# A change to a kernel

A Trainium2 kernel in raw Bass. Each change is traced through the code before it is run; then its result is given, and at the end why.

## The inputs

From the reference program:

~~~python
D_MODEL = 1024
BATCH = 1
SEQ = 256
DEPTH = 2
CHUNK = 64
N_META = 16
N_PAD = CHUNK - N_META
N_MIXERS = 2
RMS_EPS = 1e-6
L2_EPS = 1e-6
GDN_QK_HEADS = 8
GDN_V_HEADS = 16
GDN_HEAD_DIM = 128
GDN_CONV = 4
GDN_KEY_DIM = GDN_QK_HEADS * GDN_HEAD_DIM
GDN_VAL_DIM = GDN_V_HEADS * GDN_HEAD_DIM
GDN_QKV_DIM = 2 * GDN_KEY_DIM + GDN_VAL_DIM
GDN_IN = GDN_QKV_DIM + GDN_VAL_DIM + 2 * GDN_V_HEADS
ML_HEADS = 4
ML_QK_DIM = 128
ML_V_DIM = 256
ML_GATE_CAP = 15.0
ML_QK_TOT = ML_HEADS * ML_QK_DIM
ML_V_TOT = ML_HEADS * ML_V_DIM
ML_IN = 2 * ML_QK_TOT + 2 * ML_V_TOT + 2 * ML_HEADS
FFN_DIM = 2816
FFN_CONV = 3
N_GDN_LAYERS = (DEPTH + 1) // 2
N_ML_LAYERS = DEPTH // 2
DEPTH_2 = 1
MEM_LEN = 256
CHUNK_2 = 128
SG_GROUPS = 8
SG_GROUP_DIM = 64
SG_WIDTH = SG_GROUPS * SG_GROUP_DIM
MLA_HEADS = 8
MLA_NOPE = 64
MLA_ROPE = 32
MLA_V = 64
MLA_QK = MLA_NOPE + MLA_ROPE
MLA_Q_RANK = 384
MLA_KV_RANK = 256
MLA_WIDTH = MLA_HEADS * MLA_V
MEM_HEADS = 4
MEM_HEAD_DIM = 128
N_BRANCH = 3
def setup_inputs(seed=0):
    out = dict(first_inputs(seed))
    for name, value in second_inputs(seed + 1).items():
        if name != "x":
            out[name + "_2"] = value
    return out
def setup_inputs(seed=0):
    import zlib
    import numpy as np
    out = dict(_drawn_inputs(seed))
    spreads = {}
    factors = {'ffn_conv_b': 4.093,
     'ffn1_norm_2': 5.904,
     'mix_norm_2': 5.487,
     'b_gate_2': 8.0,
     'sg_ln_g_2': 22.352,
     'sg_ln_b_2': 47.763,
     'sg_b_2': 3.609,
     'mla_cq_norm_2': 8.0,
     'mla_ckv_norm_2': 8.0,
     'mla_q_norm_2': 8.0,
     'mla_k_norm_2': 8.0,
     'mem_norm_2': 8.0,
     'mem_q_norm_2': 8.0,
     'mem_k_norm_2': 8.0,
     'ffn2_norm_2': 6.057}
    for name, (base, spread) in spreads.items():
        noise = np.random.default_rng([zlib.crc32(name.encode()), seed]).standard_normal(out[name].shape)
        drawn = base * np.exp(spread * noise) if base else spread * noise
        out[name] = __import__('jax').numpy.asarray(drawn.astype(out[name].dtype))
    for name, factor in factors.items():
        out[name] = (out[name] * factor).astype(out[name].dtype)
    return out
~~~

## The kernel

This version passes the check below. Parts that the changes do not touch are left out, as marked.

~~~python
from contextlib import ExitStack
import numpy as np
import concourse.bass as bass
from concourse import mybir
F32 = mybir.dt.float32
F32R = mybir.dt.float32r
I32 = mybir.dt.int32
ALU = mybir.AluOpType
ACT = mybir.ActivationFunctionType
AX_X = mybir.AxisListType.X
P = 128
D = 1024
DB = D // P
SEQ = 256
META = 16
T = META + SEQ
TILES = [(0, META), (META, P), (META + P, P)]
# ... lines 18 to 20 left out
ML_H = 4
MLA_H, NOPE, ROPE, QK = 8, 64, 32, 96
MEM_H = 4
EPS = 1e-6
# ... lines 25 to 34 left out
A_STEP = 384
A_AT = 17408
# ... lines 37 to 55 left out
        self.name, self.slabs, self.parts, self.per_product, self.blocks, self.split = name, slabs, parts, per_product, blocks, split
# ... lines 57 to 59 left out
    out, slab, product, part = {}, 0, 0, 0
    for args in PHASES:
        ph = Phase(*args)
        ph.slab0, ph.product0, ph.part0 = slab, product, part
# ... lines 64 to 66 left out
        ph.end = product
# ... lines 68 to 70 left out
        ph = out[name]
        ph.word0 = word
# ... lines 73 to 75 left out
SLAB_OF = [ph for ph in PLAN.values() for _ in range(ph.slabs)]
# ... lines 77 to 79 left out
    ph = SLAB_OF[n]
    return ph.part0 + (n - ph.slab0 + 1) * ph.parts
CONST_COLS, PARAM_COLS = {}, {}
def columns(table, sizes):
    at = 0
    for name, n in sizes:
        table[name] = (at, n)
# ... lines 87 to 102 left out
    def sem(self, name):
        if name not in self.sems:
            self.sems[name] = self.make_sem(name)
        return self.sems[name]
    def begin(self, name):
        self.pos[name] = 0
    def inc(self, ins, name, step=None):
        self.pos[name] = self.pos.get(name, 0) + 1
        if step is not None:
            key = (name, step)
            assert self.seen.get(key, self.pos[name]) == self.pos[name], key
            self.seen[key] = self.pos[name]
        self.seen[name] = max(self.seen.get(name, 0), self.pos[name])
        return ins.then_inc(self.sem(name), 1)
    def value(self, name, step, turn=0):
        per = self.counts.get(name, 1)
        at = per if step == "last" else self.counts.get((name, step), 1)
# ... lines 120 to 122 left out
    def at(self, name, step="last", turn=0):
        return self.sem(name), self.value(name, step, turn)
    def own(self, eng, name, turn=0):
        n = self.pos.get(name, 0)
        if n > 0:
            eng.wait_ge(self.sem(name), n if isinstance(turn, int) and turn == 0 else turn * self.counts.get(name, 1) + n)
def program(nc, x_t, meta_t, mem_t, positions, stream, consts, params, sg_w_t, sg_bias, out_t, counts):
    with ExitStack() as ctx:
# ... lines 131 to 135 left out
        S = Steps(make_sem, counts)
        def sb(name, shape, dt=F32):
# ... lines 138 to 150 left out
        with nc.sbuf_tensor("work_r", [P, WORK], F32R) as t:
            work_r = t
        work = sb("work", [P, WORK])
        ps = [ctx.enter_context(nc.psum_tensor(f"bank{i}", [P, 512], F32))[:, :] for i in range(8)]
        def cn(name, lo=0, n=None):
            at, size = CONST_COLS[name]
            return Cn[:, at + lo:at + lo + (size if n is None else n)]
        def pm(name, col=0):
            at, _ = PARAM_COLS[name]
            return Pm[:, at + col:at + col + 1]
        def area(at, *shape, of=None):
            n = int(np.prod(shape))
            v = (work if of is None else of)[:, at:at + n]
            if len(shape) == 2:
                v = v.rearrange("p (a b) -> p a b", b=shape[1])
            if len(shape) == 3:
                v = v.rearrange("p (a b c) -> p a b c", b=shape[1], c=shape[2])
            return v
        ident, ones = cn("ident"), cn("ones")
# ... lines 170 to 192 left out
        def split_slab(eng, which, s, ph=None, i=None):
# ... lines 194 to 210 left out
        def each_product(eng, name, size, body, table=None, turns=None, split=None, late=None, lag=0, between=None,
# ... lines 212 to 225 left out
            def ahead(j, i):
                n = ph.slab0 + j
                s = SPLIT_AT[n] + SPLIT_SLOTS
                if s < len(SPLITS) and SPLITS[s] - SLOTS <= n and not (name == "gdn_qkv" and s > SPLIT_AT[ph.slab0] + ph.slabs - 1):
                    split_slab(eng, split, s, ph, i)
                    if i is None:
                        assert prepared[split] == s
                        prepared[split] += 1
            def unit(j, i, per_turn_, end=None):
# ... lines 235 to 241 left out
                if split and not (begin == "split" and per_turn_ == 0 and j == ph.parts - 1):
                    lo, hi = j * size * ph.per_product, (j + 1) * size * ph.per_product
                    slabs = range(lo // ph.parts, hi // ph.parts)
                    if begin == "split" and j == 0:
                        ahead(0, None)
                    for slab in slabs if end is None else slabs[:-1]:
                        ahead(slab, None if per_turn_ == 0 else i)
                if not body_first:
# ... lines 250 to 256 stand in the diff
            done = lag
            if turns >= 2:
# ... lines 259 to 263 left out
                done += turns * per_turn
                if split:
# ... lines 266 to 272 stand in the diff
        def stream_pe(pe, name, x, n, between=None, lead=0, after_block=None, after_lead=None):
            ph = PLAN[name]
            kb = ph.blocks // ph.parts
            def slab(j, i, looped):
# ... lines 277 to 334 left out
        A_HI, A_LO = (area(A_AT + i * DB * A_STEP, DB, A_STEP, of=work_r) for i in range(2))
        A2_HI, A2_LO = (area(A2_AT + i * DB * SEQ, DB, SEQ, of=work_r) for i in range(2))
        STEPS = 8
        def split_act(act, use, src, hi, blocks, n, ready=None):
            S.begin("x_hi")
            per = blocks // STEPS
            for i in range(STEPS):
                if ready is not None:
                    ready(per * i + per - 1)
                k = slice(per * i, per * i + per)
                S.inc(act.activation(hi[:, k, 0:n], src[:, k, 0:n], ACT.Copy), "x_hi", i)
        def split_dve(dve, use, src, hi, lo, blocks, n):
            S.begin("x_lo")
            per = blocks // STEPS
            for i in range(STEPS):
                k = slice(per * i, per * i + per)
                dve.wait_ge(*S.at("x_hi", i, use))
                S.inc(dve.tensor_tensor(lo[:, k, 0:n], src[:, k, 0:n], hi[:, k, 0:n].bitcast(F32), ALU.subtract), "x_lo", i)
        def split_input(pe, hi, lo, n, arrive=None):
            seen = set()
            def x(m, k):
                if arrive is not None and k not in seen:
                    seen.add(k)
                    arrive(k)
                return hi[:, k, 0:n], lo[:, k, 0:n]
            return x
        def by_step(pe, use, per=1):
            return lambda k: pe.wait_ge(*S.at("x_lo", k // per, use)) if k % per == 0 else None
        gain = lambda name, base=0: (lambda k: pm(name, base + k))
        stat = {"norm": ps[4], "pre": ps[4], "cq": ps[6], "ckv": ps[7], "mem": ps[7]}
# ... lines 365 to 368 left out
        def square(act, k, src, n, kind="norm"):
# ... lines 370 to 372 left out
        def norm_act(act, use, src, blocks, n, width, ready=None, kind="norm", table=True):
# ... lines 374 to 397 left out
        def norm_pe(pe, use, blocks, n, kind="norm"):
# ... lines 399 to 403 left out
        def input_sum_pe(pe, use, k, n=SEQ):
            pe.wait_ge(*S.at("pre_act", f"sq{k}", use))
            mm = pe.matmul(stat["pre"][:, 0:n], ones, sq[:, k, 0:n], start=(k == 0), stop=(k == DB - 1))
            if k == DB - 1:
                S.begin("pre_pe")
                S.inc(mm, "pre_pe", "sums")
        def norm_dve(dve, use, n, src, gain, dst, blocks, add=None, kind="norm", after=None):
# ... lines 411 to 416 left out
            for k in range(blocks + (1 if after is None else 2)):
# ... lines 418 to 420 left out
                if add is not None and 1 <= k <= blocks:
                    dve.wait_ge(*S.at(f"{kind}_dve", f"k{k - 1}", use))
# ... lines 423 to 425 left out
        rrow = sb("rrow", [HV, 2, T])
        def rown_squares(act, squares):
            for src, dst in squares:
                act.activation(dst, src, ACT.Square).then_inc(S.sem("rown_squares"), 1)
        def rown_act(act, use, squares, n, rows, scale, eps, table=True):
            S.begin("rown_act")
            rown_squares(act, squares)
            if table:
                act.preload_act_table(ACT.Sqrt)
# ... lines 435 to 455 stand in the diff
        raw_c = area(8704, 4, T + 3)
# ... lines 457 to 474 left out
        def tile4(v):
            return v.rearrange("p (a b) -> p a b", b=P)
# ... lines 477 to 493 left out
        raw = [area(f_at + i * 2 * (T + 2), 2, T + 2) for i in range(2)]
# ... lines 495 to 497 left out
        mlT = area(0, 24, T)
        v_tok = area(6528, 3, 8, P)
        bc2 = area(9600, 2, ML_H, T)
# ... lines 501 to 516 stand in the diff
            return bass.AP(ap_tensor.tensor, offset, [[0, P], *[list(d) for d in dims]])
        PSA, PSB, PSC, PSD = ps[4], ps[5], ps[6], ps[7]
# ... lines 519 to 525 stand in the diff
# ... lines 526 to 571 left out
        at, n = PARAM_COLS["gdn_conv"]
# ... lines 573 to 663 left out
                inc(dve.tensor_copy(St0[:, 4 * b:4 * b + 4, :], tile4(ps[b])), "S" if b else None)
# ... lines 665 to 680 left out
                inc(act.activation(St0[:, 4 * b:4 * b + 4, :], tile4(ps[b]), ACT.Copy), "S" if b == 3 else None)
# ... lines 682 to 781 left out
        def group_dve(dve, g, last):
# ... lines 783 to 802 left out
            for l in range(1, L1):
                for c in CHUNKS:
                    B = buf[c]
# ... lines 806 to 829 left out
            inc(dve.tensor_tensor(St2, St2, tile4(bank(1, 3)), ALU.add), "S")
        def group_act(act, g, last):
# ... lines 832 to 834 left out
            for c in CHUNKS:
                B = buf[c]
# ... lines 837 to 864 left out
        def group_pe(pe, g):
# ... lines 866 to 890 left out
            for l in range(1, L1):
                for c in CHUNKS:
                    B = buf[c]
# ... lines 894 to 901 left out
                for c in CHUNKS:
                    B = buf[c]
# ... lines 904 to 1007 left out
        def conv_up_act(act, layer):
            taps, bias = ffn_params(layer)
            def project(un):
# ... lines 1011 to 1013 left out
                for m in range(2):
                    un.was_read(act, m)
                    S.inc(act.activation(y_gu[p2][:, m, :], raw[p2][:, m, 2:T + 2], ACT.Identity, bias=bias[:, un.u, m:m + 1],
                                         scale=taps[:, un.u, m, 2:3]), "up_tap", m)
            def silu(un):
                S.begin("up_act")
# ... lines 1020 to 1026 stand in the diff
                p2 = un.j % 2
# ... lines 1028 to 1032 left out
            def late(un):
                p2 = un.j % 2
                S.begin("up_dve")
                for t in range(2):
                    if t:
                        S.own(dve, "up_dve", un.u + FB * layer + 2)
                    for m in range(2):
                        if t == 0:
                            dve.wait_ge(*S.at("up_tap", m, turn=un.u + FB * layer + 2))
# ... lines 1042 to 1048 stand in the diff
                pool.wait_ge(*S.at("up_act", turn=un.u + 22 * layer + 2))
# ... lines 1050 to 1058 left out
        def ml_rows_act(act):
            inc = lambda ins, step=None: S.inc(ins, "mlr_act", step)
            act.wait_ge(*S.at("mlr_dve", "raw"))
            inc(act.activation(mrow[M_Y], mrow[M_Y], ACT.Tanh, scale=1.0 / 15.0))
            inc(act.activation(mrow[M_LI], mrow[M_LI], ACT.Tanh, scale=1.0 / 15.0), "tanh")
            S.own(act, "mlr_act")
            inc(act.activation(mrow[M_E], mrow[M_Y], ACT.Abs))
            S.own(act, "mlr_act")
            inc(act.activation(mrow[M_E], mrow[M_E], ACT.Exp, scale=-15.0))
            S.own(act, "mlr_act")
            inc(act.activation(mrow[M_E], mrow[M_E], ACT.Ln, bias=1.0), "ln")
        def ml_floor_act(act):
            inc = lambda ins, step=None: S.inc(ins, "mlr_act", step)
            act.wait_ge(*S.at("mlr_dve", "m"))
            inc(act.activation(mrow[M_EM], mrow[M_T], ACT.Exp, scale=-1.0), "em")
# ... lines 1074 to 1100 left out
        def ml_rows_pe(pe):
            pe.wait_ge(*S.at("mlr_dve", "c"))
# ... lines 1103 to 1112 stand in the diff
            pool.dma_start(scr_m[ML_H:2 * ML_H, :], mrow[M_EM]).then_inc(S.sem("ml_rows_out"), 16)
            pool.wait_ge(S.sem("ml_rows_out"), 32)
            pool.dma_start(bc2, on_all(scr_m, 0, (ML_H * T, 2), (T, ML_H), (1, T))).then_inc(S.sem("ml_rows_in"), 16)
        def ml_in_act(act):
            def body(un):
# ... lines 1118 to 1224 stand in the diff
        kmem = mix[:, :, :].rearrange("p a b -> p (a b)")[:, 0:1024].rearrange("p (a b) -> p a b", b=SEQ)
# ... lines 1226 to 1230 left out
        def mem_pool(pool):
            pool.wait_ge(*S.at("norm_add", 7, 3))
# ... lines 1233 to 1244 stand in the diff
                un.ready(act)
                un.free(act.activation(kmem[:, j, :], un.bank()[:, 0:SEQ], ACT.Copy))
# ... lines 1247 to 1261 left out
        def up_act(act, name):
            def body(un):
# ... lines 1264 to 1270 stand in the diff
                un.ready(dve, 0)
# ... lines 1272 to 1275 left out
            def late(un):
                S.begin("up_hid")
# ... lines 1278 to 1284 stand in the diff
                h = h2_new[:, un.j % 4, :]
# ... lines 1286 to 1300 left out
        def input_dve(dve, k, use, gain_of, n=SEQ):
# ... lines 1302 to 1307 left out
        def input_scale_dve(dve, use, n=SEQ):
# ... lines 1309 to 1319 left out
        def down_dve(dve, name, late=None):
# ... lines 1321 to 1357 left out
                un.ready(dve), un.free(dve.tensor_tensor(dst(un.j), un.bank()[:, 0:SEQ], scale2, ALU.mult))), turns=0, split="lo")
# ... lines 1359 to 1442 left out
        sq_q = area(u_at, 8, SEQ)
        sq_k = sq2[:, 0:2048].rearrange("p (a b) -> p a b", b=SEQ)
# ... lines 1445 to 1488 left out
                mm.then_inc(product_done, 1)
        def rot_pe(pe, i):
            if i == 0:
                pe.wait_ge(*S.at("mla_act", "q"))
                pe.wait_ge(*S.at("rown_act", "root", 3))
            if i == 4:
                pe.wait_ge(*S.at("mla_dve", "gained"))
            if i >= 2:
                pe.wait_ge(*S.at("mla_dve", f"rope{i - 2}"))
            S.inc(pe.matmul(ps[(7, 4)[i % 2]][0:QK, :], cn("rot")[0:QK, :], qk16[0:QK, 2 * i:2 * i + 2, :].rearrange("p a b -> p (a b)"),
# ... lines 1499 to 1511 left out
        def mla_v_act(act):
            act.wait_ge(*S.at("sg_dve", "y3"))
            for c in range(2):
                un = Unit(MV, 1, c, 0, 0)
                un.ready(act)
                un.free(act.activation(vtk[:, c, :], un.bank(), ACT.Copy))
        def mla_k_dve(dve):
            dve.wait_ge(*S.at("rown_act", "root", 3))
            for h in range(8):
                un = Unit(MK, 1, h, 0, 0)
                un.ready(dve)
                un.free(dve.tensor_tensor(qk16[0:QK, 8 + h, :], un.bank()[0:QK, 0:SEQ], cqT[0:QK, 3, :], ALU.add))
# ... lines 1524 to 1538 left out
        def heads_dve(dve):
            dve.wait_ge(S.sem("mla_rows_in"), 32)
            S.own(dve, "mla_dve")
            for i in (0, 4, 1, 5, 2, 6, 3, 7):
                x = qk16[0:QK, 2 * i:2 * i + 2, :]
# ... lines 1544 to 1550 stand in the diff
            pool.dma_start(sq_k, on_all(scr_q, 8 * SEQ, (SEQ, 8), (1, SEQ))).then_inc(S.sem("mla_rows_in"), 16)
        mem_sq = area(2048, 8, SEQ)
        def mem_rows_dve(dve):
# ... lines 1554 to 1556 left out
            for h in range(4):
                for x, gain, off in ((qmT, "mq_norm", 0), (kmem, "mk_norm", 4)):
                    S.inc(dve.scalar_tensor_tensor(out=x[:, h, :], in0=x[:, h, :], scalar=pm(gain), in1=mem_rows[:, off + h, :],
# ... lines 1560 to 1566 stand in the diff
            pool.dma_start(mem_rows, on_all(scr_c, 0, (SEQ, 8), (1, SEQ))).then_inc(S.sem("mem_rows_in"), 16)
# ... lines 1568 to 1574 left out
        def scores_pe(pe, h):
            causal, rows, part, q, k, v, _ = head(h)
            if h == 0:
                pe.wait_ge(*S.at("mla_dve", "heads"))
# ... lines 1579 to 1651 left out
            def between(j):
                scores_pe(pe, j)
                if j >= 1:
                    turn_pe(pe, j - 1)
                if j >= 2:
                    values_pe(pe, j - 2)
# ... lines 1658 to 1690 left out
            def between(j):
                softmax_dve(dve, j)
                if j == 9:
                    split_branch_dve(dve, 0)
# ... lines 1695 to 1740 left out
        def _(sp):
# ... lines 1742 to 1747 left out
            for n, ph in enumerate(SLAB_OF):
# ... lines 1749 to 1754 left out
                sp.dma_start(ring[:, n % SLOTS, 0:size],
                             stream[word:word + P * size].rearrange("(p c) -> p c", p=P)).then_inc(weights_in[n % SLOTS], 16)
# ... lines 1757 to 1760 left out
        def _(pool):
            pool.dma_start(hs[:, :, 0:META], meta_t.rearrange("(k p) t -> p k t", p=P)).then_inc(S.sem("meta_in"), 16)
# ... lines 1763 to 1766 left out
# ... lines 1767 to 1773 stand in the diff
# ... lines 1774 to 1784 left out
        def _(act):
# ... lines 1786 to 1801 left out
            split_act(act, 2, qkv[:, 16:32, :], O_HI, 16, T, ready=lambda k: act.wait_ge(*S.at("gate_dve", turn=k + 4)))
            evac_mix_act(act, "gdn_out", 1)
            for layer in range(2):
                if layer:
# ... lines 1806 to 1808 left out
# ... lines 1809 to 1817 stand in the diff
# ... lines 1818 to 1857 left out
# ... lines 1858 to 1867 stand in the diff
            gates_act(act)
            each_product(act, "branches", 3, nothing, split="hi")
            split_act(act, 9, merged, M_HI, 8, SEQ, ready=lambda k: act.wait_ge(*S.at("merge_pool", k)))
# ... lines 1871 to 1876 left out
        def _(dve):
# ... lines 1878 to 1917 left out
            for layer in range(2):
                if layer:
# ... lines 1920 to 1931 stand in the diff
# ... lines 1932 to 1960 left out
# ... lines 1961 to 1973 stand in the diff
# ... lines 1974 to 1984 left out
        def _(pe):
# ... lines 1986 to 1988 left out
            def gates_block(k):
# ... lines 1990 to 1998 left out
                pe.wait_ge(*S.at("x_lo", k, 4))
# ... lines 2000 to 2009 left out
            stream_pe(pe, "gdn_z", a_parts(1, T), T)
# ... lines 2011 to 2022 stand in the diff
# ... lines 2023 to 2037 left out
            stream_pe(pe, "in_qm", in_x, SEQ)
# ... lines 2039 to 2045 stand in the diff
            pe.wait_ge(*S.at("sg_act", "tok1"))
# ... lines 2047 to 2049 left out
            rot_pe(pe, 2)
# ... lines 2051 to 2057 stand in the diff
            rot_pe(pe, 6)
# ... lines 2059 to 2082 left out
        for at, src in places:
# ... lines 2084 to 2129 left out
        at, n = CONST_COLS[name]
# ... lines 2131 to 2150 left out
    row_of = np.zeros((P, 31))
# ... lines 2152 to 2165 left out
        at, n = PARAM_COLS[name]
# ... lines 2167 to 2180 left out
    for name, src in (("ffn1_norm", "ffn1_norm_2"), ("mix_norm", "mix_norm_2"), ("ffn2_norm", "ffn2_norm_2"), ("mem_norm", "mem_norm_2"),
                      ("b_gate", "b_gate_2"), ("sg_g", "sg_ln_g_2"), ("sg_b", "sg_ln_b_2"), ("cq_norm", "mla_cq_norm_2"),
                      ("ckv_norm", "mla_ckv_norm_2"), ("mq_norm", "mem_q_norm_2"), ("mk_norm", "mem_k_norm_2")):
# ... lines 2184 to 2212 left out
~~~

## The check

Each version is built for the chip and then run in the instruction-level simulator with its race detector on. The run must end, and the outputs must be finite and agree with the reference within bounds. A version can fail by a data race, a semaphore race, a deadlock, NaN or inf, wrong values, a read of memory that it has not written, or a refusal by the build. The simulator fills memory that was never written with NaN and refuses most reads of bytes that still belong to an earlier tile.

## Change 1, to the kernel above

~~~diff
--- before.py
+++ after.py
@@ -250,7 +250,11 @@
                     body(Unit(ph, size, j, i, per_turn_))
                 if end == "body":
                     ahead(slabs[-1], None)
-                if not split_last and late is not None and j >= lag:
+                if end == "late":
+                    for older in range(j - lag + (1 if split_last else 0), j + 1):
+                        late(Unit(ph, size, older, 0, 0))
+                    ahead(slabs[-1], None)
+                elif not split_last and late is not None and j >= lag:
                     late(Unit(ph, size, j - lag, i, per_turn_))
             for j in range(lag):
                 unit(j, 0, 0)
@@ -266,7 +270,7 @@
                     prepared[split] += turns * SLOTS
             for j in range(done, total):
                 unit(j, 0, 0, end if j == total - 1 else None)
-            for j in range(total - lag if late is not None else total, total):
+            for j in range(total - lag if late is not None and end != "late" else total, total):
                 late(Unit(ph, size, j, 0, 0))
         def nothing(unit):
             pass
@@ -435,21 +439,21 @@
             act.wait_ge(*S.at("rown_pe", "sums", use))
             if use:
                 act.wait_ge(*S.at("rown_dve", "rows", use - 1))
-            S.inc(act.activation(rrow[0:rows, 1, 0:n], ps[5 if use == 4 else 4][0:rows, 0:n], ACT.Sqrt, bias=eps[0:rows, :], scale=scale), "rown_act", "root")
+            S.inc(act.activation(rrow[0:rows, 1, 0:n], ps[5 if use == 3 else 4][0:rows, 0:n], ACT.Sqrt, bias=eps[0:rows, :], scale=scale), "rown_act", "root")
         def rown_dve(dve, use, n, rows):
             S.begin("rown_dve")
             dve.wait_ge(*S.at("rown_act", "root", use))
             S.inc(dve.reciprocal(rrow[0:rows, 0, 0:n], rrow[0:rows, 1, 0:n]), "rown_dve", "rows")
         def rown_pe(pe, use, sqr, blocks, per_row, n, rows):
             S.begin("rown_pe")
-            if use == 4:
+            if use == 3:
                 pe.wait_ge(*S.at("mla_act", "ksq"))
             else:
-                pe.wait_ge(S.sem("rown_squares"), (1, 2, 3, 5)[use])
+                pe.wait_ge(S.sem("rown_squares"), (1, 2, 4)[use])
             for k in range(blocks):
                 src = sqr(k)
                 h = k // per_row
-                mm = pe.matmul(ps[5 if use == 4 else 4][0:rows, 0:n], cn("row_of", 15 - h, rows)[0:src.shape[0], :], src,
+                mm = pe.matmul(ps[5 if use == 3 else 4][0:rows, 0:n], cn("row_of", 15 - h, rows)[0:src.shape[0], :], src,
                                start=(k == 0), stop=(k == blocks - 1))
             S.inc(mm, "rown_pe", "sums")
         qkv = area(0, 32, T)
@@ -501,16 +505,14 @@
         mrow = [work[0:ML_H, 11776 + i * T:11776 + (i + 1) * T] for i in range(9)]
         M_LI, M_Y, M_E, M_ONE, M_B, M_C, M_M, M_EM, M_T = range(9)
         mcol = sb("mcol", [P, 3, ML_H])
-        Wt = [[area(14300 + (3 * i + t) * T, T) for t in range(3)] for i in range(2)]
-        Pt = [[area(14300 + (6 + 3 * i + t) * T, T) for t in range(3)] for i in range(2)]
-        den = area(14300 + 12 * T, 2, T)
-        hT = area(14300 + 14 * T, 8, T)
-        mbc = area(9600, ML_H, T)
-        hsq = area(0, 8, T)
+        Wt = [[area(14300 + 656 * h + at, T - t0) for t0, at in ((0, 0), (META, T), (META + P, T + 2 * P))] for h in range(ML_H)]
+        num_sq = [area(11776 + 2 * T * i, 2, T) for i in range(2)]
+        den = [area(11776 + 4 * T + 2 * T * i, 2, T) for i in range(2)]
+        mrms = area(9600, ML_H, T)
+        hT = area(18108, 8, T)
         scratch = nc.dram_tensor("rows_scratch", (64, T), F32, kind="Internal").ap()
         scr_o = nc.dram_tensor("rows_scratch_o", (HV, T), F32, kind="Internal").ap()
         scr_m = nc.dram_tensor("rows_scratch_m", (2 * ML_H, T), F32, kind="Internal").ap()
-        scr_h = nc.dram_tensor("rows_scratch_h", (ML_H, T), F32, kind="Internal").ap()
         scr_q = nc.dram_tensor("rows_scratch_q", (16, SEQ), F32, kind="Internal").ap()
         scr_c = nc.dram_tensor("rows_scratch_c", (8, SEQ), F32, kind="Internal").ap()
         def on_all(ap_tensor, offset, *dims):
@@ -519,7 +521,7 @@
         def b4(v, c):
             return v.rearrange("p (a b) -> p a b", b=P)[:, :, 0:c]
         O_HI, O_LO = area(0, HV, T, of=work_r), area(8704 + 16 * T, HV, T, of=work_r)
-        ML_HI, ML_LO = area(0, DB, T, of=work_r), area(DB * T, DB, T, of=work_r)
+        ML_HI, ML_LO = area(DB * T, DB, T, of=work_r), area(18108 + DB * T, DB, T, of=work_r)
         BA = Unit(PLAN["gdn_ba"], 1, 0, 0, 0)
         def rows_act(act):
             BA.ready(act)
@@ -1020,7 +1022,7 @@
                 act.wait_ge(*S.at("up_dve", turn=un.u + FB * layer + 2))
                 act.wait_ge(*S.at("up_pool", turn=un.u + FB * layer))
                 S.inc(act.activation(silu_g[un.j % 2], y_gu[un.j % 2][:, 0, :], ACT.Silu), "up_act")
-            each_product(act, f"up{layer}", 2, project, ACT.Silu, split="hi", late=silu, lag=1)
+            each_product(act, f"up{layer}", 2, project, ACT.Silu, split="hi", late=silu, lag=1, end="late")
         def conv_up_dve(dve, layer):
             taps, bias = ffn_params(layer)
             def body(un):
@@ -1042,7 +1044,7 @@
                         y = y_gu[p2][:, m, :]
                         S.inc(dve.scalar_tensor_tensor(out=y, in0=raw[p2][:, m, t:t + T], scalar=taps[:, un.u, m, t:t + 1], in1=y,
                                                        op0=ALU.mult, op1=ALU.add), "up_dve")
-            each_product(dve, f"up{layer}", 2, body, split="lo", late=late, lag=1, split_last=True)
+            each_product(dve, f"up{layer}", 2, body, split="lo", late=late, lag=1, split_last=True, end="late")
         def conv_up_pool(pool, layer):
             def body(un):
                 S.begin("up_pool")
@@ -1103,10 +1105,23 @@
             for c, (t0, n) in enumerate(TILES):
                 mm = pe.transpose(PSB[0:n, c * ML_H:(c + 1) * ML_H], mrow[M_C][:, t0:t0 + n], ident[0:ML_H, 0:ML_H])
             S.inc(mm, "mlr_pe")
-        def ml_cols_dve(dve):
-            dve.wait_ge(*S.at("mlr_pe"))
-            for c, (t0, n) in enumerate(TILES):
-                S.inc(dve.tensor_copy(mcol[0:n, c, :], PSB[0:n, c * ML_H:(c + 1) * ML_H]), "mcol_dve")
+        def ml_distances(dve, heads):
+            inc = lambda ins, step=None: S.inc(ins, "mld_dve", step)
+            if 0 in heads:
+                dve.wait_ge(*S.at("mlr_pe"))
+                for c, (t0, n) in enumerate(TILES):
+                    inc(dve.tensor_copy(mcol[0:n, c, :], PSB[0:n, c * ML_H:(c + 1) * ML_H]))
+                dve.wait_ge(S.sem("ml_rows_in"), 16)
+            for h in heads:
+                for c, (t0, n) in enumerate(TILES):
+                    inc(dve.scalar_tensor_tensor(out=Wt[h][c][0:n, :], in0=bc2[0:n, 0, h, t0:T], scalar=-1.0,
+                                                 in1=cn("causal")[0:n, 0:T - t0], op0=ALU.mult, op1=ALU.add), f"D{h}" if c == 2 else None)
+        def ml_weights_act(act, heads):
+            for h in heads:
+                act.wait_ge(*S.at("mld_dve", f"D{h}"))
+                for c, (t0, n) in enumerate(TILES):
+                    w = Wt[h][c][0:n, :]
+                    S.inc(act.activation(w, w, ACT.Exp, bias=mcol[0:n, c, h:h + 1]), "mlw_act", f"W{h}" if c == 2 else None)
         def ml_pool(pool):
             pool.wait_ge(*S.at("mlr_act", "em"))
             pool.dma_start(scr_m[0:ML_H, :], mrow[M_M]).then_inc(S.sem("ml_rows_out"), 16)
@@ -1118,107 +1133,174 @@
                 if un.j >= 16:
                     un.was_read(act)
                     S.inc(act.activation(mlT[:, un.u, :], mlT[:, un.u, :], ACT.Sigmoid), "ml_sigmoid")
-            each_product(act, "ml_in", 1, body, turns=0, split="hi",
-                         between=lambda slab: ml_rows_act(act) if slab == 1 else ml_floor_act(act) if slab == 3 else None)
+            def between(slab):
+                if slab == 1:
+                    ml_rows_act(act)
+                if slab == 3:
+                    ml_floor_act(act)
+                if slab in (7, 8):
+                    ml_weights_act(act, (0, 1) if slab == 7 else (2, 3))
+                if slab == 11:
+                    ml_values_act(act, 0)
+                    ml_values_act(act, 1)
+            each_product(act, "ml_in", 1, body, turns=0, split="hi", between=between)
         def ml_in_dve(dve):
             def body(un):
                 un.ready(dve)
                 un.free(dve.tensor_tensor(mlT[:, un.u, :], un.bank()[:, 0:T], rs[:, 0, 0:T], ALU.mult))
-            each_product(dve, "ml_in", 1, body, turns=0, split="lo", between=lambda slab: ml_decay_dve(dve) if slab == 2 else None,
-                         begin="body")
+            def between(slab):
+                if slab == 2:
+                    ml_decay_dve(dve)
+                if slab in (6, 7):
+                    ml_distances(dve, (0, 1) if slab == 6 else (2, 3))
+            each_product(dve, "ml_in", 1, body, turns=0, split="lo", between=between, begin="body")
+        def ml_in_pe(pe, slab):
+            if slab == 5:
+                ml_rows_pe(pe)
+            if slab == 10:
+                ml_read(pe, 16)
+                ml_values_pe(pe, 0)
+                ml_values_pe(pe, 1)
+            if slab == 11:
+                ml_values_pe(pe, 2)
+        def ml_values_pe(pe, c):
+            t0, n = TILES[c]
+            if c == 2:
+                pe.wait_ge(*S.at("ml_act", "v0.1"))
+            for k in range(8):
+                mm = pe.transpose(ps[4 + 2 * (c % 2) + k // 4][0:n, (k % 4) * P:(k % 4 + 1) * P], mlT[:, 8 + k, t0:t0 + n], ident)
+                if k % 4 == 3:
+                    S.inc(mm, "ml_pe", f"v{c}.{k // 4}")
+        def ml_values_act(act, c):
+            t0, n = TILES[c]
+            for q in range(2):
+                act.wait_ge(*S.at("ml_pe", f"v{c}.{q}"))
+                S.inc(act.activation(v_tok[0:n, c, 4 * q:4 * q + 4, :], tile4(ps[4 + 2 * (c % 2) + q][0:n, :]), ACT.Copy), "ml_act", f"v{c}.{q}")
         def ml_read(eng, last):
             for j in range(last - 4, last):
                 Unit(PLAN["ml_in"], 1, j, 0, 0).was_read(eng)
+        def ml_bank(h, i):
+            return ps[4 * ((h + 1) % 2) + i]
         def ml_scores(h, c):
-            bank4 = ps[4 * (h % 2):4 * (h % 2) + 4]
-            return (bank4[3][:, 0:T], bank4[0][:, 0:2 * P], bank4[0][:, 2 * P:3 * P])[c]
+            return (ml_bank(h, 3)[:, 0:T], ml_bank(h, 0)[:, 0:2 * P], ml_bank(h, 0)[:, 2 * P:3 * P])[c]
         def ml_pe(pe):
             inc = lambda ins, step=None: S.inc(ins, "ml_pe", step)
-            ml_read(pe, 24)
-            for c, (t0, n) in enumerate(TILES):
-                for k in range(8):
-                    mm = pe.transpose(ps[4 + k // 4][0:n, (k % 4) * P:(k % 4 + 1) * P], mlT[:, 8 + k, t0:t0 + n], ident)
-                    if k % 4 == 3:
-                        inc(mm, f"v{c}.{k // 4}")
-                if c < 2:
-                    pe.wait_ge(*S.at("ml_act", f"v{c}.1"))
-            pe.wait_ge(*S.at("ml_act", "v2.1"))
             def scores(h):
                 if h >= 2:
-                    pe.wait_ge(*S.at("ml_dve", f"h{h - 2}"))
+                    pe.wait_ge(*S.at("ml_act", f"root{h - 2}"))
                 for c, (t0, n) in enumerate(TILES):
                     out = ml_scores(h, c)
                     inc(pe.matmul(out[0:n, :], mlT[:, 4 + h, t0:t0 + n], mlT[:, h, t0:T], start=True, stop=True), f"S{h}.{c}")
+            def numerators(h):
+                pe.wait_ge(*S.at("ml_dve", f"P{h}.2"))
+                if h >= 2:
+                    pe.wait_ge(*S.at("ml_act", f"raw{h - 2}"))
+                for c, (t0, n) in enumerate(TILES):
+                    weights, kw = Wt[h][c][0:n, :], dict(start=(c == 0), stop=(c == 2))
+                    pe.matmul(ml_bank(h, 1)[:, t0:T], v_tok[0:n, c, 2 * h, :], weights, **kw)
+                    pe.matmul(ml_bank(h, 2)[:, t0:T], v_tok[0:n, c, 2 * h + 1, :], weights, **kw)
+                    mm = pe.matmul(ml_bank(h, 3)[:, t0:T], ones[0:n, :], weights, **kw)
+                inc(mm, f"num{h}")
+            def sums(h):
+                pe.wait_ge(*S.at("ml_act", f"den_sq{h}"))
+                out = ml_bank(h, 0)[:, 0:T]
+                pe.matmul(out, ones, num_sq[h % 2][:, 0, :], start=True, stop=False)
+                pe.matmul(out, ones, num_sq[h % 2][:, 1, :], start=False, stop=False)
+                inc(pe.matmul(out, ones, den[h % 2][:, 1, :], start=False, stop=True), f"sums{h}")
+            pe.wait_ge(*S.at("ml_act", "v2.1"))
             scores(0)
-            for h in range(ML_H):
-                if h + 1 < ML_H:
-                    scores(h + 1)
-                bank4 = ps[4 * (h % 2):4 * (h % 2) + 4]
-                for c, (t0, n) in enumerate(TILES):
-                    if c == 0:
-                        pe.wait_ge(*S.at("ml_dve", f"P{h}.2"))
-                    Pm_ = Pt[h % 2][c][0:n, 0:T - t0]
-                    kw = dict(start=(c == 0), stop=(c == 2))
-                    pe.matmul(bank4[1][:, t0:T], v_tok[0:n, c, 2 * h, :], Pm_, **kw)
-                    pe.matmul(bank4[2][:, t0:T], v_tok[0:n, c, 2 * h + 1, :], Pm_, **kw)
-                    mm = pe.matmul(bank4[3][:, t0:T], ones[0:n, :], Pm_, **kw)
-                inc(mm, f"num{h}")
+            ml_read(pe, 24)
+            scores(1)
+            numerators(0)
+            numerators(1)
+            sums(0)
+            scores(2)
+            sums(1)
+            scores(3)
+            numerators(2)
+            numerators(3)
+            sums(2)
+            sums(3)
+        DEN_SCALE = (2.0 * EPS) ** 0.5
         def ml_act(act):
             inc = lambda ins, step=None: S.inc(ins, "ml_act", step)
-            for c, (t0, n) in enumerate(TILES):
-                for q in range(2):
-                    act.wait_ge(*S.at("ml_pe", f"v{c}.{q}"))
-                    inc(act.activation(v_tok[0:n, c, 4 * q:4 * q + 4, :], tile4(ps[4 + q][0:n, :]), ACT.Copy), f"v{c}.{q}")
+            act.preload_act_table(ACT.Sqrt)
+            ml_values_act(act, 2)
+            def squares(h):
+                act.wait_ge(*S.at("ml_pe", f"num{h}"))
+                if h >= 2:
+                    act.wait_ge(*S.at("ml_pe", f"sums{h - 2}"))
+                for m in range(2):
+                    inc(act.activation(num_sq[h % 2][:, m, :], ml_bank(h, 1 + m)[:, 0:T], ACT.Square))
+                for m in range(2):
+                    inc(act.activation(hT[:, 2 * h + m, :], ml_bank(h, 1 + m)[:, 0:T], ACT.Copy), f"raw{h}" if m else None)
+                act.wait_ge(*S.at("ml_dve", f"den{h}"))
+                inc(act.activation(den[h % 2][:, 1, :], den[h % 2][:, 0, :], ACT.Square, scale=DEN_SCALE), f"den_sq{h}")
+            def root(h):
+                act.wait_ge(*S.at("ml_pe", f"sums{h}"))
+                inc(act.activation(mrms[:, h, :], ml_bank(h, 0)[:, 0:T], ACT.Sqrt, scale=1.0 / 256), f"root{h}")
+            def high(h):
+                for k in (2 * h, 2 * h + 1):
+                    act.wait_ge(*S.at("mln_dve", k))
+                    S.inc(act.activation(ML_HI[:, k, :], hT[:, k, :], ACT.Copy), "x_hi", k)
+            S.begin("x_hi")
+            for pair in ((0, 1), (2, 3)):
+                for stage in (squares, root, high):
+                    for h in pair:
+                        stage(h)
+        def ml_gate_pool(pool):
+            pool.wait_ge(*S.at("ml_sigmoid"))
             for h in range(ML_H):
-                for c, (t0, n) in enumerate(TILES):
-                    act.wait_ge(*S.at("ml_dve", f"D{h}.{c}"))
-                    w = Wt[h % 2][c][0:n, 0:T - t0]
-                    inc(act.activation(w, w, ACT.Exp, bias=mcol[0:n, c, h:h + 1]), f"W{h}.{c}")
+                pool.wait_ge(*S.at("ml_act", f"raw{h}"))
+                o = mlT[:, 16 + 2 * h:18 + 2 * h, :]
+                S.inc(pool.tensor_tensor(o, o, hT[:, 2 * h:2 * h + 2, :], ALU.mult), "mlg_pool", h)
         def ml_dve(dve):
             inc = lambda ins, step=None: S.inc(ins, "ml_dve", step)
             own = lambda: S.own(dve, "ml_dve")
-            dve.wait_ge(S.sem("ml_rows_in"), 16)
-            S.own(dve, "mcol_dve")
-            def distances(h):
-                for c, (t0, n) in enumerate(TILES):
-                    inc(dve.scalar_tensor_tensor(out=Wt[h % 2][c][0:n, 0:T - t0], in0=bc2[0:n, 0, h, t0:T], scalar=-1.0,
-                                                 in1=cn("causal")[0:n, 0:T - t0], op0=ALU.mult, op1=ALU.add), f"D{h}.{c}")
-            distances(0)
-            for h in range(ML_H):
+            def weights(h):
+                dve.wait_ge(*S.at("mlw_act", f"W{h}"))
                 for c, (t0, n) in enumerate(TILES):
                     dve.wait_ge(*S.at("ml_pe", f"S{h}.{2 if c else 0}"))
-                    dve.wait_ge(*S.at("ml_act", f"W{h}.{c}"))
-                    inc(dve.scalar_tensor_tensor(out=Pt[h % 2][c][0:n, 0:T - t0], in0=ml_scores(h, c)[0:n, :], scalar=P ** -0.5,
-                                                 in1=Wt[h % 2][c][0:n, 0:T - t0], op0=ALU.mult, op1=ALU.mult), f"P{h}.{c}")
-                if h + 1 < ML_H:
-                    own()
-                    distances(h + 1)
+                    w = Wt[h][c][0:n, :]
+                    inc(dve.scalar_tensor_tensor(out=w, in0=ml_scores(h, c)[0:n, :], scalar=P ** -0.5, in1=w, op0=ALU.mult, op1=ALU.mult),
+                        f"P{h}.{c}")
+            def denominator(h):
                 dve.wait_ge(*S.at("ml_pe", f"num{h}"))
+                if h >= 2:
+                    dve.wait_ge(*S.at("ml_act", f"den_sq{h - 2}"))
+                d, dn = den[h % 2][:, 0, :], ml_bank(h, 3)[:, 0:T]
+                inc(dve.scalar_tensor_tensor(out=d, in0=dn, scalar=-1.0, in1=bc2[:, 1, h, :], op0=ALU.mult, op1=ALU.max))
                 own()
-                dn = ps[4 * (h % 2) + 3][:, 0:T]
-                inc(dve.scalar_tensor_tensor(out=den[:, 0, :], in0=dn, scalar=-1.0, in1=bc2[:, 1, h, :], op0=ALU.mult, op1=ALU.max))
+                inc(dve.tensor_tensor(d, d, dn, ALU.max), f"den{h}")
+            def scale(h):
+                dve.wait_ge(*S.at("ml_act", f"root{h}"))
+                inc(dve.reciprocal(mrms[:, h, :], mrms[:, h, :]))
                 own()
-                inc(dve.tensor_tensor(den[:, 0, :], den[:, 0, :], dn, ALU.max))
-                own()
-                inc(dve.reciprocal(den[:, 1, :], den[:, 0, :]))
-                own()
-                inc(dve.tensor_tensor(hT[:, 2 * h, :], ps[4 * (h % 2) + 1][:, 0:T], den[:, 1, :], ALU.mult))
-                inc(dve.tensor_tensor(hT[:, 2 * h + 1, :], ps[4 * (h % 2) + 2][:, 0:T], den[:, 1, :], ALU.mult), f"h{h}")
-            own()
-        def ml_norm_pool(pool):
-            pool.wait_ge(*S.at("rown_dve", "rows", 2))
-            pool.dma_start(scr_h, rrow[0:ML_H, 0, :]).then_inc(S.sem("ml_norm_out"), 16)
-            pool.wait_ge(S.sem("ml_norm_out"), 16)
-            pool.dma_start(mbc, on_all(scr_h, 0, (T, ML_H), (1, T))).then_inc(S.sem("ml_norm_in"), 16)
-        def ml_gate_dve(dve):
-            dve.wait_ge(*S.at("ml_sigmoid"))
-            S.inc(dve.tensor_tensor(mlT[:, 16:24, :], hT, mlT[:, 16:24, :], ALU.mult), "mlg_dve")
-        def ml_norm_dve(dve):
-            dve.wait_ge(S.sem("ml_norm_in"), 16)
-            S.own(dve, "mlg_dve")
-            for k in range(8):
-                S.inc(dve.scalar_tensor_tensor(out=hT[:, k, :], in0=mlT[:, 16 + k, :], scalar=pm("ml_norm", k), in1=mbc[:, k // 2, :],
-                                               op0=ALU.mult, op1=ALU.mult), "mln_dve", k)
+                dve.wait_ge(*S.at("mlg_pool", h))
+                for k in (2 * h, 2 * h + 1):
+                    S.inc(dve.scalar_tensor_tensor(out=hT[:, k, :], in0=mlT[:, 16 + k, :], scalar=pm("ml_norm", k), in1=mrms[:, h, :],
+                                                   op0=ALU.mult, op1=ALU.mult), "mln_dve", k)
+            def low(h):
+                for k in (2 * h, 2 * h + 1):
+                    dve.wait_ge(*S.at("x_hi", k, 5))
+                    S.inc(dve.tensor_tensor(ML_LO[:, k, :], hT[:, k, :], ML_HI[:, k, :].bitcast(F32), ALU.subtract), "x_lo", k)
+            weights(0)
+            weights(1)
+            denominator(0)
+            denominator(1)
+            scale(0)
+            weights(2)
+            scale(1)
+            weights(3)
+            S.begin("x_lo")
+            low(0)
+            low(1)
+            denominator(2)
+            denominator(3)
+            scale(2)
+            low(2)
+            scale(3)
+            low(3)
         h2 = hs[:, :, META:T]
         memn = area(4096, DB, SEQ)
         mem_sq0 = area(0, DB, SEQ)
@@ -1233,12 +1315,13 @@
             pool.dma_start(memn, mem_t.rearrange("(k p) t -> p k t", p=P)).then_inc(S.sem("mem_in"), 16)
             pool.wait_ge(S.sem("mem_in"), 16)
             for k in range(DB):
-                S.inc(pool.tensor_tensor(mem_sq0[:, k, :], memn[:, k, :], memn[:, k, :], ALU.mult), "mem_squares", k)
+                S.inc(pool.tensor_tensor(mem_sq0[:, k, :], memn[:, k, :], memn[:, k, :], ALU.mult), "mem_squares")
+            for k in range(1, DB):
+                S.own(pool, "mem_squares")
+                S.inc(pool.tensor_tensor(mem_sq0[:, 0, :], mem_sq0[:, 0, :], mem_sq0[:, k, :], ALU.add), "mem_squares")
         def mem_norm_pe(pe):
-            for k in range(DB):
-                pe.wait_ge(*S.at("mem_squares", k))
-                mm = pe.matmul(stat["mem"][:, 0:SEQ], ones, mem_sq0[:, k, :], start=(k == 0), stop=(k == DB - 1))
-            S.inc(mm, "mem_pe", "sums")
+            pe.wait_ge(*S.at("mem_squares"))
+            S.inc(pe.matmul(stat["mem"][:, 0:SEQ], ones, mem_sq0[:, 0, :], start=True, stop=True), "mem_pe", "sums")
         def mem_k_act(act, products):
             for j in products:
                 un = Unit(PLAN["mem_k"], 1, j, 0, 0)
@@ -1264,7 +1347,7 @@
                 un.was_read(act, 0)
                 S.begin("up_silu")
                 S.inc(act.activation(sg2[un.j % 4], sg2[un.j % 4], ACT.Silu), "up_silu")
-            each_product(act, name, 2, body, ACT.Silu, split="hi", lag=1)
+            each_product(act, name, 2, body, ACT.Silu, split="hi", lag=1, end="body")
         def up_dve(dve, name):
             turn = lambda un: un.u + (FB if name == "up3" else 0)
             def body(un):
@@ -1278,7 +1361,7 @@
                 un.was_read(dve, 1)
                 dve.wait_ge(*S.at("up_silu", turn=turn(un)))
                 S.inc(dve.tensor_tensor(h2_new[:, un.j % 4, :], h2_new[:, un.j % 4, :], sg2[un.j % 4], ALU.mult), "up_hid")
-            each_product(dve, name, 2, body, split="lo", late=late, lag=1, split_last=True)
+            each_product(dve, name, 2, body, split="lo", late=late, lag=1, split_last=True, end="late")
         def up_pool2(pool, name):
             def body(un):
                 turn = un.u + (FB if name == "up3" else 0) + 4
@@ -1544,7 +1627,7 @@
                 S.inc(dve.tensor_tensor(x, x, (sq_q if i < 4 else sq_k)[0:QK, 2 * i % 8:2 * i % 8 + 2, :], ALU.mult), "mla_dve",
                       "heads" if i == 7 else None)
         def mla_pool(pool):
-            pool.wait_ge(*S.at("rown_dve", "rows", 4))
+            pool.wait_ge(*S.at("rown_dve", "rows", 3))
             pool.dma_start(scr_q, rrow[:, 0, 0:SEQ]).then_inc(S.sem("mla_rows_out"), 16)
             pool.wait_ge(S.sem("mla_rows_out"), 16)
             pool.dma_start(sq_q, on_all(scr_q, 0, (SEQ, 8), (1, SEQ))).then_inc(S.sem("mla_rows_in"), 16)
@@ -1560,7 +1643,7 @@
                                                    op0=ALU.mult, op1=ALU.mult), "memq_dve")
             S.own(dve, "memq_dve")
         def mem_rows_pool(pool):
-            pool.wait_ge(*S.at("rown_dve", "rows", 3))
+            pool.wait_ge(*S.at("rown_dve", "rows", 2))
             pool.dma_start(scr_c, rrow[0:8, 0, 0:SEQ]).then_inc(S.sem("mem_rows_out"), 16)
             pool.wait_ge(S.sem("mem_rows_out"), 16)
             pool.wait_ge(*S.at("sg_pe", "tok1"))
@@ -1767,7 +1850,7 @@
             conv_up_pool(pool, 0)
             square_sums_pool(pool, 1, "norm", 2, T)
             ml_pool(pool)
-            ml_norm_pool(pool)
+            ml_gate_pool(pool)
             square_sums_pool(pool, 2, "norm", 3, T)
             conv_up_pool(pool, 1)
             square_sums_pool(pool, 3, "norm", 4, T)
@@ -1809,9 +1892,6 @@
                     norm_act(act, 1, None, 8, T, D, kind="pre", table=False)
                     ml_in_act(act)
                     ml_act(act)
-                    act.wait_ge(*S.at("ml_dve"))
-                    rown_act(act, 2, [(hT, hsq)], T, ML_H, 1.0 / 256, cn("eps"))
-                    split_act(act, 5, hT, ML_HI, 8, T, ready=lambda k: act.wait_ge(*S.at("mln_dve", k)))
                     evac_mix_act(act, "ml_out", 5)
                 norm_act(act, 1 + 2 * layer, None, 8, T, D, table=False)
                 for k in range(DB):
@@ -1858,10 +1938,10 @@
             rown_squares(act, [(qmT, mem_sq[:, 0:4, :]), (kmem, mem_sq[:, 4:8, :])])
             mla_q_act(act)
             sg_tok_act(act)
-            rown_act(act, 3, [], SEQ, 8, 1.0 / P, cn("eps"), table=False)
+            rown_act(act, 2, [], SEQ, 8, 1.0 / P, cn("eps"), table=False)
             mla_k_act(act)
             mla_v_act(act)
-            rown_act(act, 4, [], SEQ, 16, 1.0 / QK, cn("eps"), table=False)
+            rown_act(act, 3, [], SEQ, 16, 1.0 / QK, cn("eps"), table=False)
             act.preload_act_table(ACT.Exp)
             prepare(act, "hi", "in_gates")
             mem_v_act(act)
@@ -1920,12 +2000,7 @@
                     input_scale_dve(dve, 1, T)
                     ml_rows_dve(dve)
                     ml_in_dve(dve)
-                    ml_cols_dve(dve)
                     ml_dve(dve)
-                    ml_gate_dve(dve)
-                    rown_dve(dve, 2, T, ML_H)
-                    ml_norm_dve(dve)
-                    split_dve(dve, 5, hT, ML_HI, ML_LO, 8, T)
                     each_product(dve, "ml_out", 1, nothing, turns=0, split="lo", end="hold")
                 mix_was_read(dve, "gdn_out" if layer == 0 else "ml_out")
                 S.begin("ffn_zero")
@@ -1961,13 +2036,13 @@
             mla_k_dve(dve)
             rope_turn_dve(dve, 0)
             rope_turn_dve(dve, 1)
-            rown_dve(dve, 3, SEQ, 8)
+            rown_dve(dve, 2, SEQ, 8)
             sg_mix_dve(dve)
             mla_gain_dve(dve)
             rope_turn_dve(dve, 2)
             rope_turn_dve(dve, 3)
             dve.wait_ge(S.sem("mem_rows_out"), 16)
-            rown_dve(dve, 4, SEQ, 16)
+            rown_dve(dve, 3, SEQ, 16)
             for i in range(4, 8):
                 rope_turn_dve(dve, i)
             mem_rows_dve(dve)
@@ -2011,12 +2086,10 @@
             stream_pe(pe, "gdn_out", split_input(pe, O_HI, O_LO, T, by_step(pe, 2, per=2)), T)
             for layer in range(2):
                 if layer:
-                    stream_pe(pe, "ml_in", split_input(pe, A_HI, A_LO, T, gates_block), T, lead=1, after_block=lambda k: input_sum_pe(pe, 1, k, T))
-                    ml_rows_pe(pe)
-                    pe.wait_ge(*S.at("mcol_dve"))
+                    stream_pe(pe, "ml_in", split_input(pe, A_HI, A_LO, T, gates_block), T, lead=1, after_block=lambda k: input_sum_pe(pe, 1, k, T),
+                              between=lambda slab: ml_in_pe(pe, slab))
                     ml_pe(pe)
-                    rown_pe(pe, 2, lambda k: hsq[:, k, :], 8, 2, T, ML_H)
-                    stream_pe(pe, "ml_out", split_input(pe, ML_HI, ML_LO, T, by_step(pe, 5)), T)
+                    stream_pe(pe, "ml_out", split_input(pe, ML_HI, ML_LO, T, by_step(pe, 5)), T, lead=1)
                 norm_pooled_pe(pe, 2 * layer, "norm", 1 + 2 * layer, T)
                 stream_pe(pe, f"up{layer}", a_parts(3 + 3 * layer, T), T, lead=1, after_block=lambda k: input_sum_pe(pe, 2 * layer, k, T))
                 stream_pe(pe, f"down{layer}", hidden_input(pe, hid_hi, hid_lo, T, "up_pool", FB * layer + 2), T)
@@ -2039,7 +2112,7 @@
             pe.wait_ge(*S.at("cq_dve", "k2", 0))
             stream_pe(pe, "mla_q", lambda m, k: cqn[:, k, :], SEQ)
             pe.wait_ge(*S.at("sg_dve", "centred"))
-            rown_pe(pe, 3, lambda k: mem_sq[:, k, :], 8, 1, SEQ, 8)
+            rown_pe(pe, 2, lambda k: mem_sq[:, k, :], 8, 1, SEQ, 8)
             sg_tok_pe(pe)
             pe.wait_ge(*S.at("ckv_dve", "k1", 0))
             stream_pe(pe, "mla_k", lambda m, k: ckvn[:, k, :], SEQ)
@@ -2051,7 +2124,7 @@
             rot_pe(pe, 3)
             mla_v_pe(pe)
             pe.wait_ge(*S.at("sg_dve", "t3"))
-            rown_pe(pe, 4, lambda k: (sq_q if k < 8 else sq_k)[0:QK, k % 8, :], 16, 1, SEQ, 16)
+            rown_pe(pe, 3, lambda k: (sq_q if k < 8 else sq_k)[0:QK, k % 8, :], 16, 1, SEQ, 16)
             rot_pe(pe, 4)
             rot_pe(pe, 5)
             mem_v_pe(pe, 0)
~~~

### Trace

1. Hunks in diff order.
   - `each_product`: a new `end == "late"` branch, and a tail range that skips `late` for it.
   - `rown_*`: the bank choice moves from `use == 4` to `use == 3`; square counts go from `(1, 2, 3, 5)` to `(1, 2, 4)`.
   - Buffers: `Wt` becomes per head; `Pt`, `mbc`, `hsq` and `scr_h` go; `num_sq`, two `den`, `mrms`, `hT`, `ML_HI` and `ML_LO` are placed.
   - `conv_up_act/dve`, `up_act/dve`: new `end=` values.
   - mLSTM: `ml_distances`, `ml_weights_act` and the values move into `ml_in`; `ml_pe/act/dve` are rewritten, `ml_gate_pool` replaces `ml_norm_pool`; semaphores `mld_dve`, `mlw_act`, `mlg_pool`; banks 0-7.
   - `mem_pool`/`mem_norm_pe`: squares summed on GpSimd, one matmul.
   - `mla_pool`: rows 4 becomes 3. `mem_rows_pool`: rows 3 becomes 2.
   - Engine programs: the mLSTM `rown` use goes, and calls with use 3 and 4 become 2 and 3 on act, dve and pe.

2. `end="late"`. With `lag=1`, the last trip on act (`split_last` false) runs `late` for `range(j - 1, j + 1)`, so j-1 and j; the tail range is then empty. On dve (`split_last=True`) the range starts at j, so only j. The dve `late` for j-1 in that mode would run in lines left out. Nothing printed contradicts once-only execution.

3. Space, columns of `work`, T=272. `mlT` 0-6528, `v_tok` 6528-9600, `bc2` 9600-11776, `mrow` 11776-14224. `Wt[h]` takes 272+256+128=656, so 14300-16924, below `A_AT` 17408. That matters because `A_HI` still feeds `ml_in` while the distances are written, and `work_r` is released before `work` is allocated, so they may share bytes. `hT` 18108-20284 and `ML_LO` 20284-22460 do cross `A_HI`/`A_LO`, but the first `hT` write follows `num0`, issued after the whole `ml_in` stream. The Trainium skill's TensorE page states that matmuls complete in program order. Closed.

4. `num_sq` 11776-12864 and `den` 12864-13952 cover `mrow`. Could the row DMAs still read it? `squares(0)` waits `num0`, which waits `P0.2`, then `W0`, then `D0`, and dve had waited `ml_rows_in` 16, issued only after `ml_rows_out` 32. Ordered. `mrms` covers `bc2[:, 0]`, whose last reads are `D3`; act waited for `D3` in `ml_weights_act`. Ordered too.

5. `ML_HI` 2176-4352 is `mlT` rows 8-15. Last readers are the value transposes; act waited on `v2.1` before `high(0)`. Scores 2 and 3 read rows 0-7 only. No overlap.

6. Banks. `ml_bank(0, i)` is 4-7, `ml_bank(1, i)` 0-3. Values: c=0 in 4, 5; c=1 in 6, 7; c=2 back in 4, 5 after `v0.1`. `scores(0)` writes 7 and 4 after `v2.1`, and act increments in order. `scores(1)` writes 3 and 0 after `ml_read(pe, 24)`. `numerators(0)` rewrites bank 7 after `P0.2`, the last score read. `scores(2)` waits `root0`, behind `sums0`, `den_sq0` and `den0`; the last covers dve's bank-7 reads. `numerators(2)` waits `raw0` for banks 5 and 6. No pair is left loose.

7. Gate. Pool waits `ml_sigmoid` and `raw{h}`, multiplies SBUF tensors in place on `mlT`, increments `mlg_pool`. `scale(h)` waits for that before overwriting `hT`; `high` waits `mln_dve` k; `low` waits `x_hi` k. Each `den`/`num_sq` slot reuse for h=2 waits `sums0` or `den_sq0`. Legal and ordered.

8. `mem_pool`: the adds chain through `S.own`, and the matmul waits for the last of 15 increments. Every byte read was written by the squares.

9. Renumbered `rown`. Square increments: uses 0 and 1 bring 1 and 2; the mem call passes two pairs, giving 4. `(1, 2, 4)[2]` = 4, right. Four `root` increments now exist, turns 0-3: turn 2 for mem rows, turn 3 for the MLA rows. `rown_dve` itself waits `S.at("rown_act", "root", use)`, so the turn number is the use number.

10. Are all other readers of the `rown` numbers moved? `mla_pool` and `mem_rows_pool` are. Two printed places lie in no hunk: `rot_pe` with `if i == 0: ... pe.wait_ge(*S.at("rown_act", "root", 3))`, and `mla_k_dve` with `dve.wait_ge(*S.at("rown_act", "root", 3))`. Before, turn 3 was the mem root, made after `sg_tok_act` and ahead of `mla_k_act`. Now turn 3 is the MLA root, the fourth increment.

11. Can the fourth increment come before dve passes `mla_k_dve`? Act's `rown_act(act, 3, ...)` waits `S.at("rown_pe", "sums", 3)`. PE's `rown_pe(pe, 3, ...)` is preceded by `pe.wait_ge(*S.at("sg_dve", "t3"))`. That call also follows `rot_pe(pe, 2)` and `rot_pe(pe, 3)`, which wait `rope0` and `rope1`.

12. On dve the order is `mla_k_dve(dve)`, `rope_turn_dve(dve, 0)`, `rope_turn_dve(dve, 1)`, `rown_dve(dve, 2, ...)`, `sg_mix_dve(dve)`. The ropes come after `mla_k_dve`. The exact line of `t3` is left out, but the rope waits alone suffice: PE needs `rope0` at `rot_pe(pe, 2)`, dve gives it only past `mla_k_dve`, which needs the fourth root, which needs PE past `rot_pe(pe, 3)`.

13. Could another increment reach the threshold? `rown_act` is incremented only at `"root"`; `rown_squares` is its own semaphore. Uses 0, 1 and 2 give three. The wait needs use 3's own increment, so the cycle dve → act → PE → dve stands on every schedule. Separately, `rot_pe(pe, 0)`, where called ahead of `rot_pe(pe, 2)`, would hold PE on a root whose sums PE itself has yet to issue.

14. Weighing. The mLSTM rewrite, though riskiest in extent, traced as ordered, and its split, bank and slot reuses close. The stale turn number in `mla_k_dve` and `rot_pe` is certain and independent of timing. The forecast is that the engines stop in the MLA part, with dve waiting for the fourth `rown_act` increment.

Verdict before the run: it deadlocks (chance of passing: 3 in 100).

### Result

The version deadlocked.

~~~text
DeadlockException: Deadlock detected!
simulate(): machine quiescent with 45 timeline(s) still parked — deadlock:
  core 0 I-1206: parked on SemWait { wait: SyncWait { sync_type: semaphore, id: 123, ant_name: Some("rown_dve"), wait_mode: sem_ge_imm, wait_value: Some(3), wait_reg: None }, receive_overhead_ns: 8 }
  core 0 I-12452: parked on SemWait { wait: SyncWait { sync_type: semaphore, id: 105, ant_name: Some("bank_free0"), wait_mode: sem_ge_imm, wait_value: Some(71), wait_reg: None }, receive_overhead_ns: 29 }
  core 0 I-3579: parked on SemWait { wait: SyncWait { sync_type: semaphore, id: 105, ant_name: Some("bank_free0"), wait_mode: sem_ge_imm, wait_value: Some(71), wait_reg: None }, receive_overhead_ns: 8 }
[cut]
~~~

## Trying a fix

Steps 10 to 13 found it. The message shows a wait for `rown_dve` at 3: the third `rows`, use 2, stands after `mla_k_dve`, which waits for `root` turn 3. The list is cut. Both stale readers, `mla_k_dve` and `rot_pe`, need turn 2, the memory root.

~~~diff
--- before.py
+++ after.py
@@ -1574,5 +1574,5 @@
             if i == 0:
                 pe.wait_ge(*S.at("mla_act", "q"))
-                pe.wait_ge(*S.at("rown_act", "root", 3))
+                pe.wait_ge(*S.at("rown_act", "root", 2))
             if i == 4:
                 pe.wait_ge(*S.at("mla_dve", "gained"))
@@ -1600,5 +1600,5 @@
                 un.free(act.activation(vtk[:, c, :], un.bank(), ACT.Copy))
         def mla_k_dve(dve):
-            dve.wait_ge(*S.at("rown_act", "root", 3))
+            dve.wait_ge(*S.at("rown_act", "root", 2))
             for h in range(8):
                 un = Unit(MK, 1, h, 0, 0)
~~~

The third `rown_act` increment needs only `rown_pe` use 2, issued before the MLA key products, so both waits clear and again name the memory root. No buffer or count changes. The remaining risk is a second fault that the stop hid, a race or wrong values in the rewritten mLSTM part or in left-out lines. Its traced slots and banks are ordered, so a pass is likely. Chance of passing: 86 in 100.

The patched version passed the check.

The run confirms that the check passes with both edits together; neither hunk was run alone, and the patched version was not run on a chip. The patch cures the fault, adds no order and gives up nothing of the change. The forecast's "needs only `rown_pe` use 2" is false: under `if use:`, `rown_act` also waits for `rown_dve` rows of use 1, and its call follows `mla_q_act` and `sg_tok_act`. No other printed place needs mending.

## Why change 1 failed

The rule, from the code: a wait whose increment lies behind that wait is never met. A second, shorter loop holds the fault as well: under `if use:`, `rown_act` for use 3 waits for the `rown_dve` rows of use 2, and `rown_dve(dve, 2, SEQ, 8)` stands behind `mla_k_dve`. Before the change, turn 3 was the memory root, whose own call came ahead of `mla_k_act`. The Trainium skill's page on hangs lists unsatisfiable semaphore waits as a cause, so a chip would hang too (not run).

The trace in hindsight. The forecast before the first run was right. Steps 10 to 12 decided it and hold. Step 11 quoted only the `rown_pe` wait of `rown_act`; the function's `rown_dve` wait closes the loop from printed lines alone. Step 2 left one case to lines not printed, step 9's first two square counts rest on them, and step 12 takes `rope0` from a body left out. Step 13's second stop, at `rot_pe(pe, 0)`, was not tested alone: both waits were mended together. The patched version's pass agrees with the closures of steps 3 to 8 as far as the simulator checks; it settles nothing about the chip.

To carry over. When a change renumbers the uses of a semaphore counted by turn, find every wait that names a turn, unedited functions included, and check that the turn still names the increment that the wait needs and that this increment does not lie behind the wait.
